# A change to a kernel

A Trainium2 kernel in raw Bass for eight cores. Each change is traced through the code before it is run; then its result is given, and at the end why.

## The inputs

From the reference program:

~~~python
D_MODEL = 1024
BATCH = 1
SEQ = 16384
DEPTH = 1
DEC_BATCH = 2
DEC_SEQ = 8192
PAST_LEN = 128
N_GROUPS = 3
WINDOWS = (128, 512, 2048)
DILATIONS = (1, 4, 16)
HEADS_PER_GROUP = 8
HEAD_DIM = 64
ATTN_WIDTH = HEADS_PER_GROUP * HEAD_DIM
QKV_WIDTH = N_GROUPS * ATTN_WIDTH
CONV_WIDTH = 512
CONV_K = 3
N_BRANCH = 2
IN_WIDTH = 3 * QKV_WIDTH + ATTN_WIDTH + 4 * CONV_WIDTH + N_BRANCH * D_MODEL
RMS_EPS = 1e-6
NEG_BIG = -1e30
kernel_name = "hybrid_dilated_attn_shortconv_encoder"
def setup_inputs(seed: int = 0) -> dict:
    key = jax.random.key(seed)
    ks = jax.random.split(key, 10)
    f32 = jnp.float32
    x_prompt = jax.random.normal(ks[0], (BATCH, SEQ, D_MODEL), f32)
    x_sample = jax.random.normal(ks[1], (DEC_BATCH, DEC_SEQ, D_MODEL), f32)
    norm_g = 1.0 + 0.02 * jax.random.normal(ks[2], (DEPTH, D_MODEL), f32)
    w_in = jax.random.normal(ks[3], (DEPTH, D_MODEL, IN_WIDTH), f32) * D_MODEL ** -0.5
    b_gate = 0.01 * jax.random.normal(ks[4], (DEPTH, N_BRANCH * D_MODEL), f32)
    conv_w = jax.random.normal(ks[5], (DEPTH, CONV_K, CONV_WIDTH), f32) * CONV_K ** -0.5
    w_attn_out = jax.random.normal(ks[6], (DEPTH, ATTN_WIDTH, D_MODEL), f32) * ATTN_WIDTH ** -0.5
    w_conv_out = jax.random.normal(ks[7], (DEPTH, CONV_WIDTH, D_MODEL), f32) * CONV_WIDTH ** -0.5
    w_o = jax.random.normal(ks[8], (DEPTH, D_MODEL, D_MODEL), f32) * D_MODEL ** -0.5
    final_g = 1.0 + 0.02 * jax.random.normal(ks[9], (D_MODEL,), f32)
    return {"x_prompt": x_prompt, "x_sample": x_sample, "norm_g": norm_g, "w_in": w_in,
            "b_gate": b_gate, "conv_w": conv_w, "w_attn_out": w_attn_out,
            "w_conv_out": w_conv_out, "w_o": w_o, "final_g": final_g}
~~~

## The kernel

This version passes the check below. Parts that the changes do not touch are left out, as marked.

~~~python
import contextlib
import numpy as np
import ml_dtypes
import concourse.bass as bass
import concourse.mybir as mybir
from concourse.bass_utils import run_bass_kernel_spmd
F32 = mybir.dt.float32
BF16 = mybir.dt.bfloat16
AF = mybir.ActivationFunctionType
ALU = mybir.AluOpType
NCORES = 8
D = 1024
INW = 9216
TOK_CORE = 4096
NOWN = 2048
XROWS = 6144
OWN0 = 1024
EPS = 1e-6
DIL = (1, 4, 16)
KTN = (17, 20, 32)
KOV = (1, 4, 16)
VB_T = 192
NT = XROWS // 128
WT = XROWS
X_BYTES = 84224
C_Q, C_K, C_V, C_ZA, C_HC, C_GB, C_GC, C_ZB, C_G = 0, 1536, 3072, 4608, 5120, 5632, 6144, 6656, 7168
CF_HB, CF_CW, CF_FL, CF_BG, CF_MH, CF_EPS = 0, 16, 28, 32, 48, 49
def _slopes():
    n = 24
    s = 2.0 ** (-8.0 * np.arange(1, n + 1) / n)
    return s.astype(np.float32).reshape(3, 8)
def _etab():
    sl = _slopes()
    out = np.zeros((24, 128, 256), np.float32)
    off = np.arange(128).astype(np.int64)
    for t, base in enumerate((-64, 64)):
        ad = np.abs((off[:, None] + base) - off[None, :])
        valid = ad <= 64
        for g in range(3):
            for h in range(8):
                e = np.exp((-sl[g, h] * DIL[g]) * ad.astype(np.float32)).astype(np.float32)
                out[g * 8 + h, :, t * 128:(t + 1) * 128] = np.where(valid, e, 0.0)
    return out.astype(ml_dtypes.bfloat16)
def _patterns():
    idx = np.arange(128)
    p = np.zeros((128, 2, 64), np.float32)
    p[:, 0, :] = (idx < 64)[:, None]
    p[:, 1, :] = (idx >= 64)[:, None]
    return p.astype(ml_dtypes.bfloat16).reshape(128, 128)
class View:
    def __init__(self, ap2d):
        self.t = ap2d.tensor
        self.off = ap2d.offset
        self.ps = ap2d.ap[0][0]
        self.base = ap2d
    def ap(self, col, dims, p0=0, npart=128):
        return bass.AP(self.t, self.off + p0 * self.ps + col, [[self.ps, npart]] + [list(d) for d in dims])
    def cols(self, c0, n, p0=0, npart=128):
        return self.ap(c0, [[1, n]], p0, npart)
class Signal:
    def __init__(self, name, step=1):
        self.name, self.step = name, step
        self.total, self.sent, self.at = 0, 0, {}
        self.h = None
    def plan(self, key):
        self.total += self.step
        self.at[key] = self.total
    def done(self, ins, key):
        self.sent += self.step
        assert self.at[key] == self.sent, (self.name, key)
        ins.then_inc(self.h, self.step)
class Lane:
    def __init__(self, eng, own=None):
        self.e, self.own = eng, own
        self.met, self.held, self.n = {}, None, 0
    def wait_ge(self, sig, value):
        if value <= self.met.get(sig.name, 0):
            return
        self.met[sig.name] = value
        if self.held is not None:
            self.e.wait_ge(*self.held)
        self.held = (sig.h, value)
    def do(self, ins):
        if self.held is not None:
            ins._wait_ge(*self.held)
            self.held = None
        return ins
    def start(self):
        if self.held is not None:
            self.e.wait_ge(*self.held)
            self.held = None
        return self.e
    def keep(self, ins):
        self.do(ins).then_inc(self.own.h, 1)
        self.n += 1
    def wait_kept(self):
        self.wait_ge(self.own, self.n)
TILES = [8, 9, 10, 11, 7] + list(range(12, 41)) + list(range(0, 7)) + list(range(41, 48))
UNITS = [(hp, h, g) for hp in range(4) for h in range(2) for g in (2, 1, 0)]
CONV = [(0, 0), (1, 0), (0, 1), (1, 1), (2, 0), (3, 0), (2, 1), (3, 1)]
CONV += [(ct, c) for c in range(2, 8) for ct in range(4)]
ROLES = ("hc", "gc", "zb", "gb")
WBLOCKS = []
# ... lines 104 to 112 left out
def block_of(u, what):
    hp, h, g = UNITS[u]
    return (hp * 2 + h) * 10 + (9 if what == "za" else 3 * (2 - g) + "qkv".index(what))
def stage_a():
# ... lines 117 to 127 left out
    out += part(0, ROLES, [3])
    out += [("conv1", 0), ("edge", 0), ("stat", 6), ("cw", 1, 3), ("norm", 5), ("conv2", 0)]
    out += part(1, ["hc", "gc"], [None])
    out += [("tr", 5), ("ht", 5), ("stat", 7), ("norm", 6)]
    out += part(1, ["zb"], [None])
    out += [("tr", 6), ("conv1", 1), ("ht", 6), ("cw", 2, 0), ("cw", 2, 1)]
    out += part(1, ["gb"], [None])
    out += [("edge", 1), ("stat", 8), ("norm", 7), ("store", 0), ("conv2", 1)]
    out += part(2, ROLES, [0])
    out += [("tr", 7), ("ht", 7), ("norm", 8)]
    out += part(2, ROLES, [1])
    out += [("tr", 8), ("ht", 8), ("cw", 2, 2), ("cw", 2, 3), ("store", 1)]
    out += part(2, ROLES, [2, 3])
    out += [("conv1", 2), ("load", 9), ("load", 10), ("conv2", 2), ("store", 2)]
    out += [("cw", 3, j) for j in range(4)] + [("load", i) for i in range(11, 14)]
    stat, norm, moved = 9, 9, []
    for k in range(3, 32):
        out.append(("conv1", k))
        while stat < NT and 3 + (stat - 10) / 1.45 <= k:
            out.append(("stat", stat))
            stat += 1
        out += [("conv2", k), ("store", k)]
        out += [st for i in moved for st in (("tr", i), ("ht", i))]
        moved = []
        while norm < NT and 3 + (norm - 9) / 1.45 <= k:
            out.append(("norm", norm))
            moved.append(norm)
            if norm + 5 < NT:
                out.append(("load", norm + 5))
            norm += 1
        if k == 28:
            out += [("w", b) for b in range(4)]
    out += [st for i in moved for st in (("tr", i), ("ht", i))]
    assert stat == NT and norm == NT
    return out
def pieces(u):
    hp, h, g = UNITS[u]
    nload = KOV[g] if h else 0
    out = [("q", u, c) for c in range(4)]
    if g == 0:
        out += [("k", u, 128 * h + 512 * c, 512) for c in range(4)]
        if not h:
            out.append(("k", u, 2048, 128))
    else:
        out += [("k", u, 512 * c, 512) for c in range(nload // 4, KTN[g] // 4)]
    return out + [("v", u, t0, min(4, KTN[g] - t0)) for t0 in range(nload, KTN[g], 4)]
def start_unit(u):
    return [("ustart", u)], [] if UNITS[u][1] else [("save", u)]
LEAD = 4
def shares(u, n):
    first = 6 if u > 0 and UNITS[u - 1][2] == 0 else (n + 3) // 4
    rest = n - first
    return [first] + [rest * (b + 1) // 3 - rest * b // 3 for b in range(3)]
def stage_b():
    out = []
    taken, issued = [0], [4]
    def ahead(n):
        while issued[0] < min(taken[0] + n, len(WBLOCKS)):
            out.append(("w", issued[0]))
            issued[0] += 1
    def take(u):
        taken[0] += 4 if UNITS[u][2] == 0 else 3
    ahead(4)
    take(0)
    out.append(("etab", 0))
    begin, end = start_unit(0)
    out.extend(begin + pieces(0) + end)
    for u, (hp, h, g) in enumerate(UNITS):
        last = u + 1 == len(UNITS)
        if h == 1 and g == 2 and hp < 3:
            out.append(("etab", hp + 1))
        if u + 3 == len(UNITS):
            out.append(("cw3",))
        if last:
            ahead(7)
            out += [("cw1",), ("chunk", 0)]
            begin, work, end = [], [("gate", 0, dt, j) for dt in range(LEAD) for j in range(2)][:-1], []
        else:
            ahead(4)
            take(u + 1)
            begin, end = start_unit(u + 1)
            work = pieces(u + 1)
        n = shares(u, len(work))
        for b in range(4):
            mine, work = work[:n[b]], work[n[b]:]
            if g == 0:
                mine.append(("za", u, b))
            fin = (u, b - 1) if g == 0 and b else (u - 1, 3) if g == 2 and u and not b else None
            out.append(("s", u, 2 * b))
            if fin and not b:
                out += [("den",) + fin, ("rec",) + fin + (0,), ("rec",) + fin + (1,)]
            out.append(("s", u, 2 * b + 1))
            if fin:
                out += [("muls",) + fin] if not b else [("den",) + fin, ("rec",) + fin + (0,)]
            if b == 1:
                out += begin
            out += mine[:-1] + [("av", u, 2 * b)]
            if fin and b:
                out.append(("rec",) + fin + (1,))
            out += mine[-1:] + [("av", u, 2 * b + 1)]
            if b == 3:
                out += end
            if g == 0:
                out.append(("thz", u, b))
            if fin and b:
                out.append(("muls",) + fin)
    ahead(8)
    return out
def stage_c():
    last = len(UNITS) - 1
    out = [("den", last, 3), ("rec", last, 3, 0)]
    mm = [0]
    def tick(b0):
        i = mm[0]
        out.append(("out", i, b0))
        mm[0] += 1
        if i:
            out.append(("fin", i - 1))
        if i + 2 < 28:
            out.append(("x3", i + 2))
    for n in range(64):
        c, dt = divmod(n, 8)
        out += [("br", c, dt, 0), ("br", c, dt, 1), ("merge", c, dt)]
        if n == 0:
            out += [("rec", last, 3, 1), ("gate", 0, LEAD - 1, 1)]
        if n == 1:
            out += [("muls", last, 3), ("cw2",), ("chunk", 1), ("x3", 0), ("x3", 1)]
        if n + LEAD < 64:
            out += [("gate",) + divmod(n + LEAD, 8) + (j,) for j in range(2)]
        if c > 0 and dt % 2 == 1:
            tick(6)
        if dt == 7 and c + 2 < 8:
            out.append(("chunk", c + 2))
        if n == 47:
            out += [("x3", i) for i in range(28, 32)]
    for k in range(4):
        tick((6, 0, 2, 4)[k])
    out.append(("fin", 31))
    return out
STAGE_A, STAGE_B, STAGE_C = stage_a(), stage_b(), stage_c()
def x_slot(i):
    return i if i < 8 else 8 + i % 6
def halves(i):
    return [(i, 0), (i, 1)] if i == 31 else [i]
def half_cols(key):
    return (512 * key[1], 512) if isinstance(key, tuple) else (0, 1024)
class Signals:
    def __init__(self):
        self.made = []
        def S(name, step=1):
            self.made.append(Signal(name, step))
            return self.made[-1]
        self.tr = S("s_tr")
        self.cp = S("s_convproj")
        self.pj = S("s_proj")
        self.sc = S("s_scores")
        self.ov = S("s_values")
        self.gt = S("s_gateproj")
        self.br = S("s_branch")
        self.wo = S("s_outproj")
        self.sq = S("s_square")
        self.hta = S("s_hT_act")
        self.hc = S("s_hc")
        self.sz = S("s_silu")
        self.ea = S("s_edge_act")
        self.qk = S("s_qk")
        self.ex = S("s_exp")
        self.va = S("s_v_act")
        self.dn = S("s_den")
        self.th = S("s_tanh_za")
        self.tg = S("s_tanh_gate")
        self.sq2 = S("s_square_out")
        self.rms = S("s_rms_out")
        self.cst = S("s_consts")
        self.nm = S("s_norm")
        self.htd = S("s_hT_dve")
        self.u = S("s_u")
        self.gz = S("s_gz")
        self.ed = S("s_edge_dve")
        self.gcs = S("s_gcs")
        self.one = S("s_ones")
        self.vb = S("s_v")
        self.rec = S("s_reciprocal")
        self.mk = S("s_masked")
        self.oacc = S("s_acc_dve")
        self.thz = S("s_silu_za")
        self.gst = S("s_ga")
        self.sg = S("s_gated")
        self.mg = S("s_merged")
        self.xs = S("s_resid")
        self.yn = S("s_y")
        self.part = S("s_first_half_out")
        self.rstd = S("s_rstd")
        self.rstd2 = S("s_rstd_out")
        self.eps = S("s_eps")
        self.eps.plan(0)
        self.act_own, self.dve_own, self.pool_own = S("s_act_own"), S("s_dve_own"), S("s_pool_own")
        many = lambda name, n: [S("%s%d" % (name, i), 16) for i in range(n)]
        self.d_xa, self.d_w, self.d_cw = many("d_xa", 14), many("d_w", 8), many("d_cw", 8)
        self.d_c, self.d_c2, self.d_gb, self.d_fg = S("d_c", 16), S("d_c2", 16), S("d_gb", 16), S("d_fg", 16)
        self.d_gcs, self.d_e = many("d_gcs", 2), many("d_e", 2)
        self.d_kl, self.d_vl, self.d_ks, self.d_vs = many("d_kl", 2), many("d_vl", 2), many("d_ks", 3), many("d_vs", 3)
        self.d_gst = many("d_gst", 2)
        self.d_la, self.d_lc = many("d_la", 2), many("d_lc", 2)
        self.d_wao, self.d_wco, self.d_gx, self.d_wo = S("d_wao", 16), S("d_wco", 16), many("d_gx", 8), many("d_wo", 8)
        self.d_x3, self.d_x3l, self.d_y = many("d_x3", 4), many("d_x3l", 4), many("d_y", 5)
        self.count()
    def count(self):
        self.hT = {}
        self.conv_use, self.piece_use, self.merge_use = [], [], []
        self.step_of = {}
        self.last_piece = {}
        early = [st for st in STAGE_B if st[0] == "gate"]
        for st in STAGE_A + STAGE_B + STAGE_C:
            kind, a = st[0], st[1:]
# ... lines 343 to 361 left out
            elif kind == "ht":
                sig = self.htd if a[0] < 9 and a[0] % 2 else self.hta
                sig.plan(a[0])
                self.hT[TILES[a[0]]] = (sig, sig.at[a[0]])
# ... lines 366 to 409 left out
            elif kind == "s":
                self.sc.plan(a)
                for hh in range(2):
                    self.ex.plan(a + (hh,))
                    self.mk.plan(a + (hh,))
            elif kind == "av":
                self.ov.plan(a)
                self.oacc.plan(a)
            elif kind == "za":
# ... lines 419 to 421 left out
                self.th.plan(a)
            elif kind == "thz":
                self.thz.plan(a)
            elif kind == "den":
                self.dn.plan(a)
            elif kind == "rec":
                self.rec.plan(a)
            elif kind == "muls":
                self.gst.plan(a)
                self.d_gst[(len(self.gst.at) - 1) % 2].plan(a)
# ... lines 432 to 434 left out
            elif kind == "cw3":
                for i in range(8):
                    self.d_gx[i].plan(0)
            elif kind == "cw2":
                for i in range(8):
                    self.d_wo[i].plan(0)
                self.d_fg.plan(0)
            elif kind == "chunk":
                self.d_la[a[0] % 2].plan(a[0])
                self.d_lc[a[0] % 2].plan(a[0])
            elif kind == "gate":
                self.gt.plan(a)
                self.tg.plan(a)
                (self.piece_use if st in early else self.merge_use).append(st)
            elif kind == "br":
                self.br.plan(a)
                self.sg.plan(a)
                self.merge_use.append(st)
            elif kind == "merge":
                self.mg.plan(a)
            elif kind == "x3":
                self.x3_signal(a[0]).plan(a[0])
            elif kind == "out":
# ... lines 458 to 468 left out
            elif kind == "fin":
                for key in halves(a[0]):
                    self.yn.plan(key)
                    self.d_y[4 if key == (31, 1) else a[0] % 4].plan(key)
        self.fin_no = {key: n for n, key in enumerate(self.gst.at)}
        self.av_no = {key: n for n, key in enumerate(self.ov.at)}
# ... lines 475 to 481 left out
    def x3_signal(self, i):
        return self.d_x3l[i - 28] if i >= 28 else self.d_x3[i % 4]
    def conv_read(self, use):
        k, what = use
        sig = {"hc": self.hc, "gc": self.u, "zb": self.sz, "gb": self.gz, "edge": self.ed}[what]
        return sig, sig.at[k]
    def piece_signal(self, use):
        if use[0] == "v":
            return self.va if UNITS[use[1]][2] == 2 else self.vb
        return self.qk
    def piece_read(self, use):
        if use[0] == "za":
            return self.thz, self.thz.at[use[1:]]
        if use[0] == "gate":
            return self.tg, self.tg.at[use[1:]]
        sig = self.piece_signal(use)
        return sig, sig.at[use]
    def merge_read(self, use):
        sig = self.tg if use[0] == "gate" else self.sg
        return sig, sig.at[use[1:]]
def build_program():
    nc = bass.Bass("TRN2", target_bir_lowering=False)
    xw = nc.dram_tensor("xw", [XROWS, D], F32, kind="ExternalInput")
    w_in = nc.dram_tensor("w_in", [INW, D], F32, kind="ExternalInput")
    w_ao = nc.dram_tensor("w_ao", [512, D], F32, kind="ExternalInput")
    w_co = nc.dram_tensor("w_co", [512, D], F32, kind="ExternalInput")
    w_o = nc.dram_tensor("w_o", [D, D], F32, kind="ExternalInput")
    gvec = nc.dram_tensor("gvec", [D], F32, kind="ExternalInput")
    fgvec = nc.dram_tensor("fgvec", [D], F32, kind="ExternalInput")
    cfp_d = nc.dram_tensor("cfp", [128, 32], F32, kind="ExternalInput")
    cbf_d = nc.dram_tensor("cbf", [128, 256], BF16, kind="ExternalInput")
    et_d = nc.dram_tensor("etab", [24 * 128, 256], BF16, kind="ExternalInput")
    y_d = nc.dram_tensor("y", [TOK_CORE, D], F32, kind="ExternalOutput")
    ga_d = nc.dram_tensor("ga_s", [4 * 128, TOK_CORE], BF16)
    gc_d = nc.dram_tensor("gc_s", [4 * 128, TOK_CORE], BF16)
    k_d = [nc.dram_tensor("k_s%d" % g, [128, KOV[g] * 128], BF16) for g in range(3)]
    v_d = [nc.dram_tensor("v_s%d" % g, [128, KOV[g] * VB_T], BF16) for g in range(3)]
    S = Signals()
    with contextlib.ExitStack() as es:
        def sb(name, shape, dt):
            return es.enter_context(nc.sbuf_tensor(name, shape, dt))
# ... lines 523 to 530 left out
        ps_t = es.enter_context(nc.psum_tensor("ps", [128, 4096], F32))
        for s in S.made:
            s.h = es.enter_context(nc.semaphore(s.name))
        hnT, wbf, etv, cf, stat = View(hnT_t[:]), View(wbf_t[:]), View(et_t[:]), View(cf_t[:]), View(stat_t[:])
        patc, patt, ident = View(cbf_t[:, 0:128]), View(patt_t[:]), View(cbf_t[:, 128:256])
        def xb(boff, nbytes, dt):
            a = X_t[:, boff // 2:(boff + nbytes) // 2]
            return View(a.bitcast(F32) if dt == F32 else a)
        def bank(b, nb=1):
            return View(ps_t[:, 512 * b:512 * (b + nb)])
        def bank_bf(b):
            return View(ps_t[:, 512 * b:512 * (b + 1)].bitcast(BF16))
# ... lines 543 to 545 left out
        U_ = [xb(40960 + 2064 * i, 2064, F32) for i in range(4)]
        GZ_ = [xb(49216 + 2056 * i, 2056, F32) for i in range(4)]
# ... lines 548 to 564 left out
        GA_ = [xb(16384, 4096, BF16), xb(40960, 4096, BF16)]
        GC_ = [xb(20480, 4096, BF16), xb(45056, 4096, BF16)]
# ... lines 567 to 572 left out
        def mrg(m, dt):
            return xb(24576 + (8 * m + dt) * 1024, 1024, BF16).base
        def tg(c, dt, j):
            return tg_[(2 * (8 * c + dt) + j) % 8]
        def conv_cols(k):
            ct, c = CONV[k]
            a0 = 1 if c == 0 else 0
            return ct, c, a0, (513 - a0 if c == 7 else 512 - a0)
        def tiles_of(g, quad, bi):
            if g == 0:
                return 4 * quad + bi, 4 * quad + bi + 1
            if g == 1:
                return 4 * bi + quad, 4 * (bi + 1) + quad
            return 4 * quad + bi, 16 + 4 * quad + bi
        def k_start(g, h):
            return OWN0 + NOWN * h - 64 * DIL[g]
        def spread(g, dst, c, per):
            if g == 0:
                return dst.ap(512 * c, [[1, 512]]), [[1, 512]]
            if g == 1:
                return dst.ap(128 * c, [[512, 4], [1, 128]]) if per else dst.ap(512 * c, [[128, 4], [1, 128]]), [[1, 4], [4, 128]]
            return dst.ap(2048 * (c // 4) + 32 * (c % 4), [[128, 16], [1, 32]]), [[1, 16], [16, 32]]
        def unit_ready(u):
            p = pieces(u)
            return [x for x in p if x[0] != "v"][-1], [x for x in p if x[0] == "v"][-1]
        SA_LAST = {b: S.conv_read([u for n, u in enumerate(S.conv_use) if (n + 1) % 6 == b][-1]) for b in range(6)}
        SA_LAST[6], SA_LAST[7] = S.hT[TILES[46]], S.hT[TILES[47]]
        PB_RING = (0, 1, 7)
        PB_LAST = {b: S.piece_read([u for n, u in enumerate(S.piece_use) if PB_RING[n % 3] == b][-1]) for b in PB_RING}
        LAST_U = len(UNITS) - 1
        def sync_program(e):
            sp = Lane(e)
            for st in STAGE_A + STAGE_B + STAGE_C:
# ... lines 606 to 620 left out
                        in_=gcs_[k % 2].cols(0, n)), k)
                elif kind == "etab":
                    hp = a[0]
                    if hp >= 2:
                        sp.wait_ge(S.mk, S.mk.at[(hp - 1) * 6 - 1, 7, 1])
                    for g in range(3):
                        src = bass.AP(et_d, (g * 8 + 2 * hp) * 128 * 256, [[256, 128], [128 * 256, 2], [1, 256]])
                        S.d_e[hp % 2].done(sp.start().dma_start(
                            out=etv.ap((hp % 2) * 1536 + g * 512, [[256, 2], [1, 256]]), in_=src), (hp, g))
                elif kind == "ustart":
                    u = a[0]
                    hp, h, g = UNITS[u]
                    if h:
                        sp.wait_ge(S.d_ks[g], S.d_ks[g].at[u - 3])
                        if u >= 2:
                            sp.wait_ge(S.sc, S.sc.at[u - 2, 7])
                        S.d_kl[u % 2].done(sp.start().dma_start(out=kt_[u % 2].cols(0, KOV[g] * 128), in_=k_d[g].ap()), u)
                        sp.wait_ge(S.d_vs[g], S.d_vs[g].at[u - 3])
                        if u >= 2:
                            sp.wait_ge(S.ov, S.ov.at[u - 2, 7])
                        S.d_vl[u % 2].done(sp.start().dma_start(out=vb_[u % 2].cols(0, KOV[g] * VB_T), in_=v_d[g].ap()), u)
                elif kind == "save":
                    u = a[0]
                    hp, h, g = UNITS[u]
                    t0 = KTN[g] - KOV[g]
                    klast, vlast = unit_ready(u)
                    sp.wait_ge(S.qk, S.qk.at[klast])
                    if hp:
                        sp.wait_ge(S.d_kl[(u - 3) % 2], S.d_kl[(u - 3) % 2].at[u - 3])
                    S.d_ks[g].done(sp.start().dma_start(out=k_d[g].ap(), in_=kt_[u % 2].cols(t0 * 128, KOV[g] * 128)), u)
                    sp.wait_ge(S.one, S.one.at[u])
                    sp.wait_ge(*S.piece_read(vlast))
                    if hp:
                        sp.wait_ge(S.d_vl[(u - 3) % 2], S.d_vl[(u - 3) % 2].at[u - 3])
                    S.d_vs[g].done(sp.start().dma_start(out=v_d[g].ap(), in_=vb_[u % 2].cols(t0 * VB_T, KOV[g] * VB_T)), u)
                elif kind == "muls":
                    u, cc = a
                    hp, h, g = UNITS[u]
                    k = S.fin_no[a] % 2
                    sp.wait_ge(S.gst, S.gst.at[a])
                    S.d_gst[k].done(sp.start().dma_start(
                        out=bass.AP(ga_d, hp * 128 * TOK_CORE + NOWN * h + 512 * cc, [[TOK_CORE, 128], [1, 512]]),
                        in_=gst_[k].base), a)
                elif kind == "cw2":
                    sp.wait_ge(S.mk, S.mk.total)
                    S.d_fg.done(sp.start().dma_start(out=fgV.base, in_=bass.AP(fgvec, 0, [[0, 128], [1, D]])), 0)
                elif kind == "chunk":
                    c = a[0]
                    m = c % 2
                    h, cc = divmod(c, 4)
                    if c == 0:
                        sp.wait_ge(S.ov, S.ov.at[LAST_U - 1, 7])
                    elif c == 1:
                        sp.wait_ge(S.ov, S.ov.at[LAST_U, 7])
                    else:
                        sp.wait_ge(S.br, S.br.at[c - 2, 7, 0])
                    for hp in range(4):
                        key = (6 * hp + 3 * h + 2, cc)
                        k = S.fin_no[key] % 2
                        sp.wait_ge(S.d_gst[k], S.d_gst[k].at[key])
                    S.d_la[m].done(sp.start().dma_start(
                        out=GA_[m].ap(0, [[512, 4], [1, 512]]),
                        in_=bass.AP(ga_d, 512 * c, [[TOK_CORE, 128], [128 * TOK_CORE, 4], [1, 512]])), c)
                    if c >= 2:
                        sp.wait_ge(S.br, S.br.at[c - 2, 7, 1])
                    for k in range(2):
                        sp.wait_ge(S.d_gcs[k], S.d_gcs[k].total)
                    S.d_lc[m].done(sp.start().dma_start(
                        out=GC_[m].ap(0, [[512, 4], [1, 512]]),
                        in_=bass.AP(gc_d, 512 * c, [[TOK_CORE, 128], [128 * TOK_CORE, 4], [1, 512]])), c)
                elif kind == "x3":
                    i = a[0]
                    if i < 4:
                        sp.wait_ge(S.gst, S.gst.total)
                        sp.wait_ge(S.ov, S.ov.total)
                        for k in range(2):
                            sp.wait_ge(S.d_gst[k], S.d_gst[k].total)
                    elif i < 28:
                        sp.wait_ge(S.d_y[i % 4], S.d_y[i % 4].at[i - 4])
                    else:
                        sp.wait_ge(S.gt, S.gt.at[3, 7, 1])
                    S.x3_signal(i).done(sp.start().dma_start(
                        out=x3_[i].base, in_=bass.AP(xw, (OWN0 + 128 * i) * D, [[D, 128], [1, D]])), i)
                elif kind == "fin":
                    i = a[0]
                    if i == 30:
                        for s in S.made:
                            if s.step == 16 and s.total and s not in S.d_y:
                                sp.wait_ge(s, s.total)
                    for key in halves(i):
                        c0, n = half_cols(key)
                        sp.wait_ge(S.yn, S.yn.at[key])
                        S.d_y[4 if key == (31, 1) else i % 4].done(sp.start().dma_start(
                            out=bass.AP(y_d, 128 * i * D + c0, [[D, 128], [1, n]]), in_=x3_[i].cols(c0, n)), key)
            for s in S.made:
                if s.step == 16 and s.total:
                    sp.wait_ge(s, s.total)
            sp.start()
        def gpsimd_program(e):
            po = Lane(e, S.pool_own)
            nstat = [0]
            def weights(sig, key, dst, col):
                sig.done(po.start().dma_start(out=dst, in_=bass.AP(w_in, col * D, [[D, 128], [1, D]])), key)
            def inverse_rms(sum_sig, key, out_sig):
                c0 = 3 * (nstat[0] % 8)
                nstat[0] += 1
                po.wait_ge(sum_sig, sum_sig.at[key])
                po.keep(e.tensor_scalar(out=stat.cols(c0 + 1, 1), in0=stat.cols(c0, 1), scalar1=1.0 / D,
                                        scalar2=EPS, op0=ALU.mult, op1=ALU.add))
                po.wait_kept()
                out_sig.done(po.do(e.tensor_tensor(out=stat.cols(c0 + 2, 1), in0=stat.cols(c0 + 1, 1),
                                                   in1=cf.cols(CF_MH, 1), op=ALU.pow)), key)
            po.keep(e.memset(cf.cols(CF_MH, 1), -0.5))
            S.eps.done(po.do(e.memset(cf.cols(CF_EPS, 1), EPS)), 0)
            for st in STAGE_A + STAGE_B + STAGE_C:
                kind, a = st[0], st[1:]
                if kind == "cw":
                    ct, j = a
                    n = 4 * ct + j
                    weights(S.d_w[n] if n < 8 else S.d_cw[n - 8], ("cw", n), cw[n].base,
                            (C_HC, C_GC, C_ZB, C_GB)[j] + ct * 128)
                elif kind == "stat":
                    inverse_rms(S.sq, a[0], S.rstd)
                elif kind == "out" and a[0] < 28:
                    inverse_rms(S.sq2, a[0], S.rstd2)
                elif kind == "w":
                    b = a[0]
                    if b < 8:
                        po.wait_ge(S.cp, S.cp.at[S.step_of[b // 4, 7], "edge"])
                    else:
                        po.wait_ge(S.pj, S.pj.at[S.last_piece[b - 8]])
                    weights(S.d_w[b % 8], b, wbf.cols((b % 8) * 1024, 1024), WBLOCKS[b])
                elif kind == "cw1":
                    po.wait_ge(S.ov, S.ov.at[LAST_U - 1, 7])
                    S.d_wao.done(po.start().dma_start(out=wao.ap(0, [[D, 4], [1, D]]),
                                                      in_=bass.AP(w_ao, 0, [[D, 128], [128 * D, 4], [1, D]])), 0)
                    S.d_wco.done(po.start().dma_start(out=wco.ap(0, [[D, 4], [1, D]]),
                                                      in_=bass.AP(w_co, 0, [[D, 128], [128 * D, 4], [1, D]])), 0)
                elif kind == "cw3":
                    po.wait_ge(S.pj, S.pj.at[unit_ready(LAST_U - 3)[1]])
                    for i in range(8):
                        dt, j = 4 + i // 2, i % 2
                        weights(S.d_gx[i], 0, gx_[i].base, C_G + 1024 * j + dt * 128)
                elif kind == "cw2":
                    po.wait_ge(S.gst, S.gst.total)
                    for dt in range(8):
                        S.d_wo[dt].done(po.start().dma_start(out=wo_[dt].base,
                                                             in_=bass.AP(w_o, dt * 128 * D, [[D, 128], [1, D]])), 0)
        def tensor_program(e):
            pe = Lane(e)
            def wait_tokens(t0, n):
                for t in range(t0 // 128, (t0 + n - 1) // 128 + 1):
                    pe.wait_ge(*S.hT[t])
            def project(bk, w, t0, n, c0=0):
                for kt in range(8):
                    ins = pe.do(e.matmul(bank(bk).cols(c0, n), lhsT=w.cols(kt * 128, 128), rhs=hnT.cols(kt * WT + t0, n),
                                         start=(kt == 0), stop=(kt == 7)))
                return ins
            def conv_bank(use):
                n = S.conv_no[use]
                if n >= 6:
                    sig, v = S.conv_read(S.conv_use[n - 6])
                    pe.wait_ge(sig, v)
                return (n + 1) % 6
            def piece_bank(use):
                n = S.piece_no[use]
                b = PB_RING[n % 3]
                sig, v = S.piece_read(S.piece_use[n - 3]) if n >= 3 else SA_LAST[b]
                pe.wait_ge(sig, v)
                return b
            def merge_bank(use):
                n = S.merge_no[use]
                b = n % 6
                if n >= 6:
                    sig, v = S.merge_read(S.merge_use[n - 6])
                elif b in PB_LAST:
                    sig, v = PB_LAST[b]
                else:
                    sig, v = S.ex, S.ex.total
                pe.wait_ge(sig, v)
                return b
            def piece_weights(b):
                pe.wait_ge(S.d_w[b % 8], S.d_w[b % 8].at[b])
                return View(wbf_t[:, (b % 8) * 1024:(b % 8 + 1) * 1024])
            def conv_weights(ct, what):
                n = 4 * ct + ROLES.index(what)
                sig = S.d_w[n] if n < 8 else S.d_cw[n - 8]
                pe.wait_ge(sig, sig.at["cw", n])
                return cw[n]
            def convolution(k, whats):
                ct, c = CONV[k]
                for what in whats:
                    wait_tokens(OWN0 + 512 * c, 512)
                    w = conv_weights(ct, what)
                    S.cp.done(project(conv_bank((k, what)), w, OWN0 + 512 * c, 512), (k, what))
            def transposes(i):
                bk = 6 + i % 2
                if i == 0:
                    pe.wait_ge(S.d_c, 16)
                if i >= 2:
                    pe.wait_ge(*S.hT[TILES[i - 2]])
                pe.wait_ge(S.nm, S.nm.at[i])
                for kt in range(8):
                    ins = pe.do(e.transpose(out=bank_bf(bk).cols(kt * 128, 128), in_=xn_[i % 4].cols(kt * 128, 128),
                                            identity=ident.base))
                S.tr.done(ins, i)
            for st in STAGE_A:
# ... lines 828 to 830 left out
                elif kind == "part":
# ... lines 832 to 837 left out
                    if t is None or t == 3:
                        S.cp.done(ins, (k, what))
                elif kind == "edge" or kind == "conv2" and a[0] >= 3:
                    k = a[0]
                    ct, c = CONV[k]
                    if k >= 3:
                        convolution(k, ("gb",))
                    if c in (0, 7):
# ... lines 846 to 849 left out
                        S.cp.done(project(b, conv_weights(ct, "gc"), tok, 1, 1), (k, "edge"))
                elif kind == "conv1" and a[0] >= 3:
                    convolution(a[0], ROLES[:3])
            for st in STAGE_B + STAGE_C:
# ... lines 854 to 879 left out
                elif kind == "s":
# ... lines 881 to 904 left out
                    S.sc.done(ins, a)
                elif kind == "av":
                    u, i = a
                    hp, h, g = UNITS[u]
# ... lines 909 to 928 left out
                elif kind == "za":
# ... lines 930 to 933 left out
                    S.pj.done(project(b, w, OWN0 + NOWN * h + 512 * cc, 512), st)
                elif kind == "gate":
                    c, dt, j = a
                    if dt < 4:
# ... lines 938 to 956 left out
                elif kind == "out":
# ... lines 958 to 961 left out
                    if b0 == 6:
                        if i >= 1:
                            pe.wait_ge(S.xs, S.xs.at[i - 1])
                        else:
                            pe.wait_ge(S.oacc, S.oacc.total)
                            pe.wait_ge(*PB_LAST[7])
                    else:
                        pe.wait_ge(S.sg, S.sg.total)
                        pe.wait_ge(S.tg, S.tg.total)
                    for nh in range(2):
                        for dt in range(8):
                            if i == 0 and nh == 0:
                                pe.wait_ge(S.d_wo[dt], 16)
                            ins = pe.do(e.matmul(bank(b0 + nh).cols(0, 512),
# ... lines 976 to 978 left out
        def scalar_program(e):
            ac = Lane(e, S.act_own)
            nstat = [0]
            def square_sum(src, out, sig, key):
                c0 = 3 * (nstat[0] % 8)
                nstat[0] += 1
                sig.done(ac.do(e.activation(out=out, in_=src, func=AF.Square, accum_out=stat.cols(c0, 1))), key)
            def copy(out, in_):
                return ac.do(e.activation(out=out, in_=in_, func=AF.Copy))
            for st in STAGE_A:
# ... lines 989 to 995 left out
                elif kind == "consts":
                    S.d_c.done(ac.start().dma_start(out=cbf_t[:], in_=cbf_d.ap()), 0)
                    S.d_c2.done(ac.start().dma_start(out=cf.cols(CF_CW, 32), in_=cfp_d.ap()), 0)
                elif kind == "ht" and not (a[0] < 9 and a[0] % 2):
                    i = a[0]
                    ac.wait_ge(S.tr, S.tr.at[i])
# ... lines 1002 to 1024 left out
            for st in STAGE_B + STAGE_C:
                kind, a = st[0], st[1:]
                if kind in ("q", "k"):
# ... lines 1028 to 1031 left out
                    if u >= 2:
                        ac.wait_ge(S.sc, S.sc.at[u - 2, 7])
                        hp2, h2, g2 = UNITS[u - 2]
                        if kind == "k" and not h2:
                            ac.wait_ge(S.d_ks[g2], S.d_ks[g2].at[u - 2])
                    elif u == 0:
                        ac.wait_ge(S.nm, S.nm.total)
                    else:
                        ac.wait_ge(S.gcs, S.gcs.total)
                    ac.wait_ge(S.pj, S.pj.at[st])
                    if kind == "q":
# ... lines 1043 to 1047 left out
                    S.qk.done(copy(out, bank(b).ap(0, dims)), st)
                elif kind == "v" and UNITS[a[0]][2] == 2:
                    u, t0, n = a
                    b = PB_RING[S.piece_no[st] % 3]
                    if u >= 2:
                        ac.wait_ge(S.ov, S.ov.at[u - 2, 7])
                        hp2, h2, g2 = UNITS[u - 2]
                        if not h2:
                            ac.wait_ge(S.d_vs[g2], S.d_vs[g2].at[u - 2])
                    else:
                        ac.wait_ge(S.nm, S.nm.total)
                    ac.wait_ge(S.pj, S.pj.at[st])
                    S.va.done(copy(vb_[u % 2].ap(t0 * VB_T, [[VB_T, n], [128, 2], [1, 64]]),
                                   bank(b).ap(0, [[128, n], [64, 2], [1, 64]])), st)
                elif kind == "s":
# ... lines 1063 to 1067 left out
                    else:
                        ac.wait_ge(S.gcs, S.gcs.total)
                        for k in range(2):
                            ac.wait_ge(S.d_gcs[k], S.d_gcs[k].total)
                    for hh in range(2):
                        ac.wait_ge(S.sc, S.sc.at[a])
                        S.ex.done(ac.do(e.activation(out=prv.cols(hh * 512, 512), in_=bank(2 + 2 * (n % 2) + hh).cols(0, 512),
                                                     func=AF.Exp, scale=0.125)), a + (hh,))
                elif kind == "den":
                    u, cc = a
                    k = S.fin_no[a] % 2
# ... lines 1079 to 1083 left out
                elif kind == "za":
# ... lines 1085 to 1089 left out
                    S.th.done(ac.do(e.activation(out=th_[k].base, in_=bank(b).cols(0, 512), func=AF.Tanh, scale=0.5)), a)
                elif kind == "gate":
                    c, dt, j = a
                    if 8 * c + dt >= 4:
# ... lines 1094 to 1119 left out
        def vector_program(e):
# ... lines 1121 to 1123 left out
            def inverse_rms_col():
                c0 = 3 * (nstat[0] % 8)
                nstat[0] += 1
                return stat.cols(c0 + 2, 1)
            for st in STAGE_A:
# ... lines 1129 to 1139 left out
                elif kind == "norm":
# ... lines 1141 to 1144 left out
                    S.nm.done(dv.do(e.scalar_tensor_tensor(out=xn_[i % 4].base, in0=xa[x_slot(i)].base, scalar=inverse_rms_col(),
                                                           in1=gb.base, op0=ALU.mult, op1=ALU.mult)), i)
                elif kind == "ht" and a[0] < 9 and a[0] % 2:
                    i = a[0]
                    dv.wait_ge(S.tr, S.tr.at[i])
# ... lines 1150 to 1160 left out
                elif kind == "conv2":
# ... lines 1162 to 1169 left out
                    if c in (0, 7):
# ... lines 1171 to 1174 left out
                        dv.wait_ge(S.ed, S.ed.at[k])
                    cw0, cw1, cw2 = (cf.cols(CF_CW + ct * 3 + j, 1) for j in range(3))
                    cav = ca.cols(0, n)
                    dv.wait_ge(S.u, S.u.at[k])
# ... lines 1179 to 1182 left out
                    dv.wait_kept()
                    dv.keep(e.scalar_tensor_tensor(out=cav, in0=U.cols(a0 + 2, n), scalar=cw2, in1=cav,
                                                   op0=ALU.mult, op1=ALU.add))
                    if k >= 2:
# ... lines 1187 to 1194 left out
            for st in STAGE_B + STAGE_C:
                kind, a = st[0], st[1:]
                if kind == "ustart":
# ... lines 1198 to 1201 left out
                    if u >= 2:
                        dv.wait_ge(S.ov, S.ov.at[u - 2, 7])
                        hp2, h2, g2 = UNITS[u - 2]
                        if not h2:
                            dv.wait_ge(S.d_vs[g2], S.d_vs[g2].at[u - 2])
                    elif u == 0:
                        dv.wait_ge(S.nm, S.nm.total)
                    dv.keep(e.memset(vb32_[u % 2].ap(32 + nload * VB_T // 2, [[VB_T // 2, nt - nload], [1, 32]]),
                                     1.0019378662109375))
# ... lines 1211 to 1213 left out
                    S.one.done(dv.do(e.tensor_copy(out=vb_[u % 2].ap(64 + VB_T * e0, [[VB_T, nov], [1, 64]]),
                                                   in_=patt.ap(64 * h, [[0, nov], [1, 64]]))), u)
                elif kind == "v" and UNITS[a[0]][2] != 2:
                    u, t0, n = a
                    b = PB_RING[S.piece_no[st] % 3]
                    if u >= 2:
                        dv.wait_ge(S.ov, S.ov.at[u - 2, 7])
                        hp2, h2, g2 = UNITS[u - 2]
                        if not h2:
                            dv.wait_ge(S.d_vs[g2], S.d_vs[g2].at[u - 2])
                    dv.wait_ge(S.pj, S.pj.at[st])
                    S.vb.done(dv.do(e.tensor_copy(out=vb_[u % 2].ap(t0 * VB_T, [[VB_T, n], [128, 2], [1, 64]]),
                                                  in_=bank(b).ap(0, [[128, n], [64, 2], [1, 64]]))), st)
                elif kind == "s":
# ... lines 1228 to 1231 left out
                    for hh in range(2):
                        p = prv.ap(hh * 512, [[256, 2], [1, 256]])
                        dv.wait_ge(S.ex, S.ex.at[a + (hh,)])
                        S.mk.done(dv.do(e.tensor_tensor(
                            out=p, in0=p, in1=etv.ap((hp % 2) * 1536 + (g * 2 + hh) * 256, [[0, 2], [1, 256]]),
                            op=ALU.mult)), a + (hh,))
                elif kind == "av":
                    u, i = a
                    g = UNITS[u][2]
                    quad, j = divmod(i, 2)
                    n = S.av_no[a]
                    if i == 0 and u:
                        dv.wait_ge(S.oacc, S.oacc.at[u - 1, 7])
                    dv.wait_ge(S.ov, S.ov.at[a])
# ... lines 1246 to 1248 left out
                    else:
# ... lines 1250 to 1253 left out
                        S.oacc.done(dv.do(e.tensor_tensor(out=out, in0=bank(6).ap(0, [[256, 2], [1, 256]]), in1=out,
                                                          op=ALU.add)), a)
                elif kind == "thz":
                    k = S.fin_no[a] % 2
                    b = PB_RING[S.piece_no[("za",) + a] % 3]
                    dv.wait_ge(S.th, S.th.at[a])
                    S.thz.done(dv.do(e.scalar_tensor_tensor(out=th_[k].base, in0=th_[k].base, scalar=1.0,
                                                            in1=bank(b).cols(0, 512), op0=ALU.add, op1=ALU.mult)), a)
                elif kind == "rec":
                    u, cc, hf = a
                    rsc = rsc_[S.fin_no[u, cc] % 2].cols(256 * hf, 256)
                    dv.wait_ge(S.dn, S.dn.at[u, cc])
                    S.rec.done(dv.do(e.reciprocal(out=rsc, in_=rsc)), a)
                elif kind == "muls":
                    u, cc = a
                    n = S.fin_no[a]
                    k = n % 2
                    rsc, th = rsc_[k], th_[k]
                    dv.wait_ge(S.oacc, S.oacc.at[u, 2 * cc + 1])
                    dv.wait_ge(S.rec, S.rec.at[u, cc, 1])
                    dv.keep(e.tensor_tensor(out=rsc.cols(0, 512, 0, 64), in0=acc.cols(cc * 512, 512, 0, 64),
                                            in1=rsc.cols(0, 512, 0, 64), op=ALU.mult))
                    dv.keep(e.tensor_tensor(out=rsc.cols(0, 512, 64, 64), in0=acc.cols(NOWN + cc * 512, 512, 64, 64),
                                            in1=rsc.cols(0, 512, 64, 64), op=ALU.mult))
                    dv.wait_ge(S.thz, S.thz.at[a])
                    if n >= 2:
                        dv.wait_ge(S.d_gst[k], S.d_gst[k].at[S.fin_keys[n - 2]])
# ... lines 1281 to 1291 left out
                elif kind == "merge":
# ... lines 1293 to 1295 left out
                    else:
                        dv.wait_ge(S.ov, S.ov.total)
                    dv.wait_ge(S.sg, S.sg.at[c, dt, 1])
                    S.mg.done(dv.do(e.tensor_tensor(out=mrg(c % 2, dt), in0=tg(c, dt, 0).base, in1=tg(c, dt, 1).base,
                                                    op=ALU.add)), a)
                elif kind == "out":
                    i, b0 = a
                    x3 = x3_[i]
                    dv.wait_ge(S.x3_signal(i), S.x3_signal(i).at[i])
                    for key in halves(i):
                        c0, n = half_cols(key)
                        dv.wait_ge(S.wo, S.wo.at[key if i == 31 else (i, 1)])
                        S.xs.done(dv.do(e.scalar_tensor_tensor(out=x3.cols(c0, n), in0=bank(b0, 2).cols(c0, n), scalar=0.5,
                                                               in1=x3.cols(c0, n), op0=ALU.mult, op1=ALU.add)), key)
                    if i == 31:
                        dv.wait_ge(S.sq2, S.sq2.at[i, 0])
                        S.part.done(dv.do(e.tensor_scalar(out=stat.cols(30, 1), in0=stat.cols(3 * ((len(TILES) + i) % 8), 1),
                                                          scalar1=1.0 / D, scalar2=EPS, op0=ALU.mult, op1=ALU.add)), i)
                elif kind == "fin":
                    i = a[0]
                    x3 = x3_[i]
                    dv.wait_ge(S.d_fg, 16)
                    if i < 28:
# ... lines 1319 to 1325 left out
                    for key in halves(i):
                        c0, n = half_cols(key)
                        S.yn.done(dv.do(e.scalar_tensor_tensor(out=x3.cols(c0, n), in0=x3.cols(c0, n), scalar=rms,
                                                               in1=fgV.cols(c0, n), op0=ALU.mult, op1=ALU.mult)), key)
        with nc.Block() as block:
# ... lines 1331 to 1335 left out
        for s in S.made:
            assert s.name.endswith("_own") or s.sent == s.total, s.name
    return nc
_CACHE = {}
def _core_layout():
    lay = []
    for c in range(4):
        lay.append((0, 4096 * c, 16384))
    for b in range(2):
        for c in range(2):
            lay.append((1 + b, 4096 * c, 8192))
    return lay
def kernel(x_prompt, x_sample, norm_g, w_in, b_gate, conv_w, w_attn_out, w_conv_out, w_o, final_g):
# ... lines 1349 to 1351 left out
    lay = _core_layout()
    if "nc" not in _CACHE:
        _CACHE["nc"] = build_program()
        _CACHE["etab"] = _etab().reshape(24 * 128, 256)
# ... lines 1356 to 1369 left out
    for (sid, t0, S) in lay:
# ... lines 1371 to 1389 left out
~~~

## The check

Each version is built for the chip and then run in the instruction-level simulator with its race detector on. The run must end, and the outputs must be finite and agree with the reference within bounds. A version can fail by a data race, a semaphore race, a deadlock, NaN or inf, wrong values, a read of memory that it has not written, or a refusal by the build. The simulator fills memory that was never written with NaN and refuses most reads of bytes that still belong to an earlier tile.

## Change 1, to the kernel above

~~~diff
--- before.py
+++ after.py
@@ -210,9 +210,18 @@
         n = shares(u, len(work))
         for b in range(4):
             mine, work = work[:n[b]], work[n[b]:]
+            if mine and mine[-1][0] in "kv" and mine[-1][3] in (1, 128):
+                mine = mine[:-2] + mine[:-3:-1]
             if g == 0:
                 mine.append(("za", u, b))
             fin = (u, b - 1) if g == 0 and b else (u - 1, 3) if g == 2 and u and not b else None
+            if last and b:
+                early, middle, late = (([("den", u, 0)], [("rec", u, 0, 0)], [("rec", u, 0, 1)]),
+                                       ([("muls", u, 0), ("den", u, 1)], [], [("rec", u, 1, 0)]),
+                                       ([], [("rec", u, 1, 1)], [("muls", u, 1)]))[b - 1]
+                out += [("s", u, 2 * b), ("s", u, 2 * b + 1)] + early + mine[:-1] + [("av", u, 2 * b)] + middle
+                out += mine[-1:] + [("av", u, 2 * b + 1), ("thz", u, b)] + late
+                continue
             out.append(("s", u, 2 * b))
             if fin and not b:
                 out += [("den",) + fin, ("rec",) + fin + (0,), ("rec",) + fin + (1,)]
@@ -235,7 +244,10 @@
     return out
 def stage_c():
     last = len(UNITS) - 1
-    out = [("den", last, 3), ("rec", last, 3, 0)]
+    out = [("den", last, 2)]
+    final = [[("rec", last, 2, 0), ("chunk", 1)], [("rec", last, 2, 1), ("muls", last, 2), ("den", last, 3)],
+             [("gate", 0, LEAD - 1, 1), ("rec", last, 3, 0)], [("rec", last, 3, 1)],
+             [("muls", last, 3), ("cw2",), ("x3", 0), ("x3", 1)]]
     mm = [0]
     def tick(b0):
         i = mm[0]
@@ -248,10 +260,7 @@
     for n in range(64):
         c, dt = divmod(n, 8)
         out += [("br", c, dt, 0), ("br", c, dt, 1), ("merge", c, dt)]
-        if n == 0:
-            out += [("rec", last, 3, 1), ("gate", 0, LEAD - 1, 1)]
-        if n == 1:
-            out += [("muls", last, 3), ("cw2",), ("chunk", 1), ("x3", 0), ("x3", 1)]
+        out += final[n] if n < 5 else []
         if n + LEAD < 64:
             out += [("gate",) + divmod(n + LEAD, 8) + (j,) for j in range(2)]
         if c > 0 and dt % 2 == 1:
@@ -703,9 +712,9 @@
                         out=x3_[i].base, in_=bass.AP(xw, (OWN0 + 128 * i) * D, [[D, 128], [1, D]])), i)
                 elif kind == "fin":
                     i = a[0]
-                    if i == 30:
+                    if i == 24:
                         for s in S.made:
-                            if s.step == 16 and s.total and s not in S.d_y:
+                            if s.step == 16 and s.total and s not in S.d_y + S.d_x3 + S.d_x3l:
                                 sp.wait_ge(s, s.total)
                     for key in halves(i):
                         c0, n = half_cols(key)
~~~

### Trace

1. Diff, in order.
 - `stage_b`, swap: when a share ends in a `k` or `v` piece whose size is 1 or 128, its last two pieces change places. Touches piece banks (0, 1, 7), `s_v` and `s_proj` counts.
 - `stage_b`, last unit, b = 1..3: a new order for `s`, `den`, `rec`, `av`, `za`, `thz`, `muls`. Touches `rsc_`, `th_`, `gst_`, each with index `fin_no % 2`.
 - `stage_c` opening: it starts with `den(last,2)`, and a `final` list covers merges 0 to 4.
 - `stage_c` loop: the blocks at n = 0 and n = 1 are replaced by `final[n]`; `chunk 1` moves to n = 0, the `x3` loads to n = 4.
 - `sync_program`, `fin`: the drain of DMA semaphores moves from i = 30 to i = 24 and skips `d_x3` and `d_x3l`.

2. Which shares does the swap hit? For u = 2 (h = 0, g = 0), `pieces` gives 4 q, 4 k of 512, the k of 128, then v at t0 = 0, 4, 8, 12 (n = 4) and 16 (n = 1): 14 pieces. `UNITS[1][2]` is 1, so shares are 4, 3, 3, 4, ending at indices 3, 6, 9, 13. Index 8 (the 128 piece) ends no share. Index 13 does, so v16 now comes before v12. With h = 1, g = 0 the v pieces start at 1, 5, 9, 13, all of 4; g = 1 and g = 2 have only size-4 pieces. The three-entry `q` tuple never reaches `mine[-1][3]`, because `"q" in "kv"` is false.

3. `unit_ready(u)` still returns v16 as the last v piece, whose `s_v` value is now one below v12's. Does anyone read tiles 12 to 15 too early? `save` copies tile 16 alone for g = 0 (t0 = 17 - 1), and v16 is its writer. The value multiplication's own waits are in left-out lines. The v12 copy precedes all of unit u's masking `tensor_tensor` instructions on VectorE, whose queue the Trainium skill's PSUM page calls strict FIFO, and the multiplication consumes those masked products. No printed fault arises here.

4. `cw3` waits on `S.pj` for `unit_ready(LAST_U - 3)[1]`, now one projection earlier. Could the `gx_` loads overwrite tokens that v12 of unit 20 reads? The address of `gx_` is left out. That same wait already precedes the `za` projections of unit 20, which read tokens 1024 to 3071; v12 reads tokens 960 + 1536 = 2496 to 3007, inside that range. A placement that was safe beside `za` is safe beside v12.

5. Last unit, u = 23 = (3, 1, 0). The order of `muls` keys is unchanged: `fin_no = {key: n for n, key in enumerate(self.gst.at)}`. There are 8 g = 0 units with 4 keys each, so (23,0) to (23,3) have numbers 28, 29, 30, 31, hence k = 0, 1, 0, 1. Each of `th_`, `rsc_` and `gst_` is shared by (23,0) with (23,2), and by (23,1) with (23,3).

6. New list, b = 1: s2, s3, den 0, projections, av2, rec 0/0, za 1, av3, thz 1, rec 0/1. b = 2: s4, s5, muls 0, den 1, projections, av4, za 2, av5, thz 2, rec 1/0. Is `th_[0]` free for za 2? muls 0, the last reader of thz 0's output, precedes za 2 in the list and thz 2 in the VectorE program. muls 0 waits `oacc` (23,1), rec 0/1 and thz 0, all earlier in that program, and the store of number 26, (20,2), issued earlier. It can finish while ScalarE is waiting, so b = 2 makes progress.

7. b = 3: s6, s7, projections, av6, rec 1/1, za 3, av7, thz 3, then muls 1 as `late`. za 3 is on ScalarE: `ac.do(e.activation(out=th_[k].base, in_=bank(b).cols(0, 512), func=AF.Tanh, scale=0.5))`, with k = 31 % 2 = 1. thz 3 on VectorE rewrites `th_[1]` in place. Has muls 1 (number 29, k = 1) read `th_[1]` by then? Its code takes `rsc, th = rsc_[k], th_[k]` and waits `S.thz.at[a]`; the product into `gst_` is in left-out lines, but that is what `th` is taken for. In the VectorE program muls 1 stands after thz 3.

8. How did the earlier order avoid this? At b = 2 it had `fin = (u, 1)`, so muls 1 ended b = 2, before za 3. In stage B only muls 2, on the other buffer, followed thz 3. The new list puts muls one block later than that, so two buffers no longer suffice: thz 1's result has to live past za 3.

9. What happens at za 3? VectorE: `dv.wait_ge(S.th, S.th.at[a])` in thz 3 waits for za 3's tanh. ScalarE: reuse of `th_[1]` must be guarded by the completion of the muls two numbers back, that is `s_ga` for (23,1). The exact wait is among the left-out lines 1085 to 1089. The passing version likely has such a guard: muls(u, 0) is followed by za(u, 2) with nothing printed on ScalarE's path that otherwise orders the overwrite after that read. With the guard, ScalarE waits for muls 1, muls 1 stands behind thz 3 on in-order VectorE, and thz 3 waits for za 3. The cycle is closed, and no schedule breaks it.

10. Could the guard be some other value? Any signal emitted by muls 1 or by its store (`d_gst`) gives the same cycle. Without one, za 3 would overwrite `th_[1]` before muls 1 reads it, and ga columns for (23,1) would be wrong or raced. No version of the left-out lines lets muls 1 read the right bytes.

11. Remaining places. `rsc_[0]`: den 2 in stage C comes after muls 0; `rsc_[1]`: den 3 comes after muls 1 in the list. `chunk 1` needs `d_gst` of keys (5,1), (11,1), (17,1), (23,1), all stored from stage B muls, so moving it before muls 2 creates no cycle by itself. The `x3` loads still follow muls 3 in list order and wait `gst.total`.

12. Drain at i = 24: before it, sync has issued every w, gst, la, lc, gx and wo DMA, and the last `chunk` (7) is issued at n = 47. `d_x3` and `d_x3l`, whose later loads might not yet be issued, are excluded; their own consumers wait on them, and the final loop waits every DMA semaphore. This hunk holds.

13. Weighing: the swap, stage C and drain hunks show no printed fault. The `th_[1]` reuse in step 9 fails on every schedule: VectorE stops at thz (23,3), ScalarE at za (23,3), and the other engines starve. The forecast is a deadlock, with a race or wrong values as the alternative only if the unseen guard differs.

Verdict before the run: it deadlocks (chance of passing: 4 in 100).

### Result

The version deadlocked.

~~~text
DeadlockException: Deadlock detected!
simulate(): machine quiescent with 22 timeline(s) still parked — deadlock:
  Core 0: ACT waits for DVE, DVE waits for ACT.
  Core 0: ACT is stuck at I-1858 (EventSemaphore, just before kernel.py:1099): s_ga (Sem134) is 29 and must be >= 30. DVE I-3575 (TensorScalarPtr, kernel.py:1291) would add 1, but comes 6 instructions after I-3569, where DVE is stuck; 2 more instructions would add to it.
  C
~~~

## Trying a fix

Step 9 found it. `s_ga` at 29 means `muls` (23,0) finished; the 30 that ACT needs comes from `muls` (23,1). That product follows `thz` (23,3) on DVE, which needs `za` (23,3). Moving `muls` before the last `za` frees `th_[1]` and keeps the new block structure.

~~~diff
--- before.py
+++ after.py
@@ -219,5 +219,5 @@
                 early, middle, late = (([("den", u, 0)], [("rec", u, 0, 0)], [("rec", u, 0, 1)]),
                                        ([("muls", u, 0), ("den", u, 1)], [], [("rec", u, 1, 0)]),
-                                       ([], [("rec", u, 1, 1)], [("muls", u, 1)]))[b - 1]
+                                       ([], [("rec", u, 1, 1), ("muls", u, 1)], []))[b - 1]
                 out += [("s", u, 2 * b), ("s", u, 2 * b + 1)] + early + mine[:-1] + [("av", u, 2 * b)] + middle
                 out += mine[-1:] + [("av", u, 2 * b + 1), ("thz", u, b)] + late
~~~

`muls` (23,1) now needs only accumulator, reciprocal and `thz` results that stand before it, so `s_ga` reaches 30 before `za` (23,3) needs it. The order of keys and every total stay the same. Stage C reuses `rsc_` only after the matching `muls`. The remaining risk is a fault the deadlock hid: the swapped v pieces, whose readers' waits are partly left out, or the moved stage C steps. Their printed waits all point backwards in the list, so a pass is likely. Chance of passing: 87 in 100.

The patched version passed the check.

The run confirms that the order is free of the deadlock and that values agree (the patched version was not run on a chip). The patch cures the fault. It gives up only the place of `muls` (23,1) behind `thz` (23,3). The forecast's "needs only accumulator, reciprocal and `thz` results" is false: `S.fin_keys[n - 2]` adds the store of number 27, (20,3), issued earlier. The other hunks were never run alone.

## Why change 1 failed

The rule is that the last reader of a rotated buffer must stand, on its in-order engine, before any step that waits for that buffer's next writer. It comes from the strict FIFO queues of ScalarE and VectorE, stated on the Trainium skill's PSUM page, and from the index `fin_no % 2`. Before the change, `fin = (u, b - 1)` placed `muls` (23,1) at the end of b = 2. The semaphore waits are the program's own, so a chip would hang too (not run).

The trace in hindsight. The forecast was right, and the cause as well. Steps 7 and 9 decided it. The message bears out the guard that step 9 inferred from left-out lines, and excludes the race of step 10.

Step 8 is false where it says: "The new list puts muls one block later than that, so two buffers no longer suffice". The patched version also has `muls` (23,1) in b = 3, one block later than the passing kernel, and passes with two buffers. What fails is its place behind `thz` (23,3) in the VectorE program.

Three lesser steps are wrong as well, without harm to the forecast. Step 2 tests the wrong unit: the pieces of unit 2 are shared out in the loop pass u = 1, so `shares` reads `UNITS[0][2]`, which is 2, and the shares come out the same. Step 11 names the wrong keys: `chunk` 1 has h = 0 and cc = 1, so it needs (2,1), (8,1), (14,1) and (20,1), which are also stored from stage B. Step 12 credits sync with the w, gx and wo DMAs, which `gpsimd_program` issues; of those it lists, sync issues gst, la and lc. It also counts `d_x3l` among the loads that might not yet be issued, but sync issues those four at n = 47, before `fin` 24.

To carry over. When steps are reordered around a buffer used in rotation by two, check that each buffer's last reader still stands, on its own in-order engine, before any step that waits for the buffer's next writer.
